# A change to a kernel

A Trainium2 kernel in Tile for eight cores. Each change is traced through the code before it is run; then its result is given, and at the end why.

## The inputs

From the reference program:

~~~python
D_MODEL = 1024
BATCH = 1
SEQ = 1024
DEPTH = 1
DEC_BATCH = 1
DEC_SEQ = 1024
PAST_LEN = 128
HEAD_DIM = 64
A_GROUPS = ((128, 1), (512, 4), (2048, 16))
A_HEADS_PER_GROUP = 4
A_HEADS = A_HEADS_PER_GROUP * len(A_GROUPS)
A_WIDTH = A_HEADS * HEAD_DIM
A_OUT = A_HEADS_PER_GROUP * HEAD_DIM
A_QBLOCK = 64
B_HEADS = 8
B_WIDTH = B_HEADS * HEAD_DIM
GRID_W = 64
NA_ROWS = 8
NA_COLS = 16
NA_QROWS = 8
NA_QCOLS = 16
ROPE_THETA = 500000.0
ROPE_DIMS = HEAD_DIM // 4
D_FF = 4 * D_MODEL
IN_COLS = 3 * A_WIDTH + 3 * B_WIDTH + 2 * D_MODEL
LN_EPS = 1e-5
DEEPNORM_ALPHA = (2.0 * DEPTH) ** 0.25
DEEPNORM_BETA = (8.0 * DEPTH) ** -0.25
NEG_INF = -1e30
kernel_name = "hybrid_dilated_neighbourhood_encoder"
_drawn_inputs = setup_float32
def setup_float32(seed: int = 0) -> dict:
    key = jax.random.key(0)
    ks = jax.random.split(key, 16)
    def nrm(k, shape, scale):
        return jax.random.normal(k, shape, jnp.float32) * scale
    return {
        'x_prompt': nrm(ks[0], (BATCH, SEQ, D_MODEL), 1.0),
        'x_sample': nrm(ks[1], (DEC_BATCH, DEC_SEQ, D_MODEL), 1.0),
        'w_in': nrm(ks[2], (DEPTH, D_MODEL, IN_COLS), D_MODEL ** -0.5),
        'b_gate': nrm(ks[3], (DEPTH, 2, D_MODEL), 0.1),
        'w_branch_a': nrm(ks[4], (DEPTH, A_OUT, D_MODEL), A_OUT ** -0.5),
        'w_branch_b': nrm(ks[5], (DEPTH, B_WIDTH, D_MODEL), B_WIDTH ** -0.5),
        'w_out': nrm(ks[6], (DEPTH, D_MODEL, D_MODEL), DEEPNORM_BETA * D_MODEL ** -0.5),
        'rel_pos_bias': nrm(ks[7], (DEPTH, B_HEADS, 2 * NA_ROWS - 1, 2 * NA_COLS - 1), 0.1),
        'ln1_g': 1.0 + nrm(ks[8], (DEPTH, D_MODEL), 0.02),
        'ln1_b': nrm(ks[9], (DEPTH, D_MODEL), 0.02),
        'w_ff1': nrm(ks[10], (DEPTH, D_MODEL, D_FF), D_MODEL ** -0.5),
        'b_ff1': nrm(ks[11], (DEPTH, D_FF), 0.02),
        'w_ff2': nrm(ks[12], (DEPTH, D_FF, D_MODEL), DEEPNORM_BETA * D_FF ** -0.5),
        'b_ff2': nrm(ks[13], (DEPTH, D_MODEL), 0.02),
        'ln2_g': 1.0 + nrm(ks[14], (DEPTH, D_MODEL), 0.02),
        'ln2_b': nrm(ks[15], (DEPTH, D_MODEL), 0.02),
    }
def setup_float32(seed=0):
    import zlib
    import numpy as np
    out = dict(_drawn_inputs(seed))
    spreads = {}
    factors = {'b_gate': 25.655,
     'rel_pos_bias': 8.0,
     'ln1_g': 7.681,
     'ln1_b': 7.326,
     'b_ff1': 19.572,
     'b_ff2': 120.487,
     'ln2_g': 24.19,
     'ln2_b': 23.892}
    for name, (base, spread) in spreads.items():
        noise = np.random.default_rng([zlib.crc32(name.encode()), seed]).standard_normal(out[name].shape)
        drawn = base * np.exp(spread * noise) if base else spread * noise
        out[name] = jnp.asarray(drawn.astype(out[name].dtype))
    for name, factor in factors.items():
        out[name] = (out[name] * factor).astype(out[name].dtype)
    return out
def setup_inputs():
    return {k: jnp.asarray(v).astype(jnp.bfloat16) for k, v in setup_float32(0).items()}
~~~

## The kernel

This version passes the check below.

~~~python
import numpy as np
import concourse.bass as bass
from concourse import mybir
from concourse.kernels.custom_comms.operand import get_peer_info
from concourse.libnrt import PhysicalAddress, logical_to_physical_core_id
BF = mybir.dt.bfloat16
F32 = mybir.dt.float32
ACT = mybir.ActivationFunctionType
ALU = mybir.AluOpType
NEG = -1e30
ALPHA = 2.0 ** 0.25
EPS = 1e-5
RG = [list(range(8))]
PW = 48
FA = 102
def input_shard_spec():
    return {}
def _np_bf16(a):
    import ml_dtypes
    return np.ascontiguousarray(np.asarray(a, dtype=np.float32).astype(ml_dtypes.bfloat16))
CCOLS = [(0, 23), (8, 31), (24, 31), (40, 24)]
CLO = [8, 0, 0, 0]
def _consts():
    half = 8
    inv = 500000.0 ** (-np.arange(half, dtype=np.float64) / half)
    ang = np.arange(1024, dtype=np.float64)[None, :] * inv[:, None]
    C = np.concatenate([np.cos(ang), np.cos(ang)], 0)
    S = np.concatenate([-np.sin(ang), np.sin(ang)], 0)
    rope = np.concatenate([C, S], 1)
    ident = np.eye(128)
    p = np.arange(128)[:, None]
    kk = np.arange(256)[None, :]
    m0 = np.where(np.abs(kk - 64 - p) <= 64, 0, NEG)
    m1a = np.where(np.abs(kk - p) <= 64, 0, NEG)
    m1b = np.where(np.abs(kk - 128 - p) <= 64, 0, NEG)
    k1 = np.arange(128)[None, :]
    m2 = np.where((k1 % 2) == (p % 2), 0, NEG)
    small = np.concatenate([ident, m0, m1a, m1b, m2, ident[::-1]], 1)
    mb = []
    for Rr in range(2):
        for Cc in range(4):
            r = 8 * Rr + p // 16
            c = 16 * Cc + p % 16
            c0, n = CCOLS[Cc]
            kr = (4 * Rr + np.arange(12))[None, :, None]
            kc = (c0 + np.arange(n))[None, None, :]
            wr = np.clip(r - 4, 0, 8)[:, :, None]
            wc = np.clip(c - 8, 0, 48)[:, :, None]
            ok = (kr >= wr) & (kr < wr + 8) & (kc >= wc) & (kc < wc + 16)
            mb.append(np.where(ok, 0, NEG).reshape(128, -1))
    maskb = np.concatenate(mb, 1)
    return _np_bf16(rope), _np_bf16(small), _np_bf16(maskb)
def kernel(tc, ins, outs):
    nc = tc.nc
    rope_c, small_c, maskb_c = _consts()
    rope_d = nc.inline_tensor(rope_c, name="rope_c")
    small_d = nc.inline_tensor(small_c, name="small_c")
    maskb_d = nc.inline_tensor(maskb_c, name="maskb_c")
    TB = maskb_c.shape[1]
    win = ins["w_in"][0].rearrange("(k p) f -> p k f", p=128)
    stgA = nc.dram_tensor("stgA", [1024, FA], F32)
    stgB = nc.dram_tensor("stgB", [1024, 128], BF)
    vbd = nc.dram_tensor("vbd", [1024, 192], BF)
    rpbd = nc.dram_tensor("rpbd", [2, 24 * PW], BF)
    from contextlib import ExitStack
    es = ExitStack()
    with es:
        P = es.enter_context(tc.tile_pool(name="persist", bufs=1))
        PS = es.enter_context(tc.tile_pool(name="ps", bufs=1, space=bass.MemoryType.PSUM))
        def ps_mm(shape, dt=F32):
            return PS.tile(shape, dt, tag="mm", name="mm", bufs=3)
        def ps_s(shape, dt=F32):
            return PS.tile(shape, dt, tag="s", name="s", bufs=2)
        def ps_t(shape, dt=BF):
            return PS.tile(shape, dt, tag="t", name="t", bufs=3)
        def ps_v(shape, dt=F32):
            return PS.tile(shape, dt, tag="t", name="t", bufs=3)
        small = P.tile([128, 1152], BF, name="small")
        xown = P.tile([128, 2, 1024], BF, name="xown")
        vecs = P.tile([128, 64], F32, name="vecs")
        hb = P.tile([128, 16], F32, name="hb")
        halfc = P.tile([128, 1], F32, name="halfc")
        nc.gpsimd.memset(halfc[:], -0.5)
        x1T = P.tile([128, 8, 256], BF, name="x1T")
        ident = small[:, 0:128]
        m0 = small[:, 128:384]
        m1 = [small[:, 384:640], small[:, 640:896]]
        m2 = small[:, 896:1024]
        J = small[:, 1024:1152]
        M = es.enter_context(tc.tile_pool(name="mid", bufs=1))
        KB = 1024
        wout = M.tile([128, 8, 1024], BF, name="wout", offset=0)
        mergedT = M.tile([128, 8, 256], BF, name="mergedT", offset=16 * KB)
        wbr = M.tile([128, 6, 1024], BF, name="wbr", offset=20 * KB)
        attnT = M.tile([128, 6, 256], BF, name="attnT", offset=32 * KB)
        sg = M.tile([128, 8, 512], BF, name="sg", offset=35 * KB)
        E = ExitStack()
        EP = E.enter_context(tc.tile_pool(name="early", bufs=1))
        WX = E.enter_context(tc.tile_pool(name="wgx", bufs=1))
        E1 = ExitStack()
        EA = E1.enter_context(tc.tile_pool(name="early1", bufs=1, side="right"))
        xT = EA.tile([128, 8, 1024], BF, name="xT")
        wqkv = EA.tile([128, 8, 960], BF, name="wqkv")
        rope = EA.tile([128, 2048], BF, name="rope")
        maskb = EA.tile([128, TB], BF, name="maskb")
        Eb = EA.tile([128, 2, 16 * PW], BF, name="Eb")
        Er = EA.tile([128, 2, 16 * PW], BF, name="Er")
        rp = EA.tile([2, 24, PW], BF, name="rp")
        vBn = EA.tile([128, 8, 192], BF, name="vBn")
        xoT = EP.tile([128, 8, 256], BF, name="xoT")
        Tb = EP.tile([128, 2, TB], BF, name="Tb")
        vecr = EP.tile([64, 128], BF, name="vecr")
        q01 = EP.tile([128, 1024], BF, name="q01")
        kz = [EP.tile([128, 1024], BF, tag=f"u{g}", name=f"kz{g}", bufs=1) for g in range(2)]
        q2 = EP.tile([128, 1024], BF, name="q2")
        k2 = EP.tile([128, 1024], BF, name="k2")
        qB = EP.tile([128, 1024], BF, name="qB")
        kBz = [EP.tile([128, 1024], BF, name=f"kBz{h}") for h in range(2)]
        nc.gpsimd.memset(kz[0][64:128, :], 0.0)
        nc.gpsimd.memset(kz[1][0:64, :], 0.0)
        nc.gpsimd.memset(q2[64:128, :], 0.0)
        nc.gpsimd.memset(k2[64:128, :], 0.0)
        nc.gpsimd.memset(kBz[0][64:128, :], 0.0)
        nc.gpsimd.memset(kBz[1][0:64, :], 0.0)
        vg0 = EP.tile([128, 9, 64], BF, name="vg0")
        vg1 = EP.tile([128, 8, 64], BF, name="vg1")
        vg2 = EP.tile([128, 8, 64], BF, name="vg2")
        vB = [EP.tile([128, 128], BF, name=f"vB{i}") for i in range(16)]
        oA = [EP.tile([128, 8, 34], F32, name=f"oA{g}") for g in range(3)]
        oB = EP.tile([128, 8, 128], BF, name="oB")
        got = {}
        def et(shape, dt, tag, bufs=2):
            return EP.tile(shape, dt, tag=tag, name=tag, bufs=bufs)
        es.enter_context(tc.manual_schedule(engines={mybir.EngineType.SP, mybir.EngineType.PE, mybir.EngineType.DVE, mybir.EngineType.Activation}))
        warm = EP.tile([128, 512], BF, name="warm")
        nc.vector.memset(warm[:], 0.0)
        pws = [ps_s([128, 512]) for _ in range(2)]
        for n in range(13):
            nc.tensor.matmul(pws[n > 6][:], warm[:, 0:128], warm[:], start=True, stop=True)
        woken = EP.tile([128, 1], F32, name="woken")
        nc.vector.memset(rp[:], 0.0)
        nc.vector.memset(rope[:, 0:1024], 1.0)
        nc.vector.memset(rope[:, 1024:2048], 0.0)
        pid = nc.partition_id()
        j = pid % 4
        nc.gpsimd.dma_start(rp[:, 4:19, 8:39], ins["rel_pos_bias"][0, bass.ds(j * 2, 2), :, :])
        nc.gpsimd.dma_start(rpbd[:, :], rp[:].rearrange("h a b -> h (a b)"))
        def ldx(*bounds):
            with tc.If(pid < 4) as br:
                for lo, hi in zip(bounds, bounds[1:]):
                    nc.sync.dma_start_transpose(out=xT[:, :, lo:hi], in_=ins["x_prompt"][0, lo:hi, :])
            with br.Else():
                for lo, hi in zip(bounds, bounds[1:]):
                    nc.sync.dma_start_transpose(out=xT[:, :, lo:hi], in_=ins["x_sample"][0, lo:hi, :])
        def ldq(a, off, n, step, w, eng=nc.sync):
            for i in range(n):
                eng.dma_start(wqkv[:, :, a + i * w:a + (i + 1) * w], win[:, :, bass.ds(j * w + off + i * step, w)])
        if True:
            ldq(0, 0, 2, 256, 64)
            nc.scalar.copy(woken[:], pws[0][:, 0:1])
            ldq(128, 768, 2, 256, 64, nc.scalar)
            ldx(0, 256)
            ldx(256, 384, 512)
            ldq(256, 512, 2, 768, 64)
            ldq(768, 2048, 1, 256, 64)
            ldq(832, 3328, 1, 512, 128)
            for p0 in (0, 64):
                nc.sync.dma_start(rope[p0:p0 + 16, :], rope_d[:, :])
            ldx(512, 768, 1024)
            ldq(640, 1536, 1, 256, 64)
            nc.sync.dma_start(small[:], small_d[:, :])
            ldq(704, 1792, 1, 256, 64)
            ldq(384, 2304, 2, 512, 128)
            for s, nm in enumerate(("x_prompt", "x_sample")):
                nc.sync.dma_start_transpose(out=xoT[:, :, s * 128:(s + 1) * 128], in_=ins[nm][0, bass.ds(pid * 128, 128), :])
            nc.sync.dma_start(vecr[0:16, :], ins["b_gate"][0].rearrange("g (k p) -> (g k) p", p=128))
            nc.sync.dma_start(vecr[16:24, :], ins["ln1_g"][0].rearrange("(k p) -> k p", p=128))
            nc.sync.dma_start(vecr[24:32, :], ins["ln1_b"][0].rearrange("(k p) -> k p", p=128))
            nc.sync.dma_start(vecr[32:64, :], ins["b_ff1"][0].rearrange("(k p) -> k p", p=128))
            nc.sync.dma_start(maskb[:], maskb_d[:, :])
            for h in range(2):
                src = bass.AP(rpbd, h * 24 * PW, [[PW, 8], [1, 16], [1, 16 * PW]])
                nc.sync.dma_start(Er[:, h, :], src)
            wg = [WX.tile([128, 2048], BF, name=f"wg{k}", offset=k * 4 * KB) for k in range(8)]
            def ldg(*ks):
                for k in ks:
                    nc.sync.dma_start(wg[k][:], win[:, k, 3840:5888])
            ldg(0)
        def proj1(hf, jobs, parts=((0, 512),)):
            pss = [ps_mm([128, 512]) for _ in jobs]
            for c, (lo, w) in enumerate(parts):
                for ps, (a, evac) in zip(pss, jobs):
                    for k in range(8):
                        nc.tensor.matmul(ps[:, lo:lo + w], wqkv[:, k, a:a + 128], xT[:, k, hf * 512 + lo:hf * 512 + lo + w],
                                         start=(k == 0), stop=(k == 7))
                        if k == 4:
                            flush()
                    if c == len(parts) - 1:
                        evac(ps, hf)
        pend = []
        spq = []
        filling = []
        exchanged = []
        def flush():
            while pend:
                pend.pop(0)[1]()
        SWAP = list(range(8, 16)) + list(range(8)) + list(range(16, 32))
        def rope_evac(dsts):
            def f(ps, hf):
                sl = slice(hf * 512, (hf + 1) * 512)
                raw = EA.tile([128, 512], BF, tag="raw", name="raw", bufs=2)
                nc.scalar.copy(raw[:], ps[:])
                rot = EA.tile([128, 512], BF, tag="t2", name="t2", bufs=1)
                t1 = EA.tile([128, 512], BF, tag="t1", name="t1", bufs=2)
                def both():
                    nc.vector.tensor_mul(rot[:], rot[:], rope[:, 1024 + hf * 512:1024 + (hf + 1) * 512])
                def put(p0, n, dst, d0):
                    nc.vector.tensor_add(dst[d0:d0 + n, sl], t1[p0:p0 + n, :], rot[p0:p0 + n, :])
                e1 = nc.vector if filling else nc.gpsimd
                work = [lambda: nc.vector.stream_shuffle(rot[:], raw[:], SWAP),
                        lambda: e1.tensor_mul(t1[:], raw[:], rope[:, hf * 512:(hf + 1) * 512]), both]
                work += [lambda d=d: put(*d) for d in dsts]
                for i, w in enumerate(work):
                    pend.append([-2 * i, w])
            return f
        def kB_evac(ps, hf):
            hs = slice(hf * 512, (hf + 1) * 512)
            nc.scalar.copy(kBz[0][0:64, hs], ps[0:64, :])
            nc.scalar.copy(kBz[1][64:128, hs], ps[64:128, :])
        ev01 = [(0, rope_evac([(0, 128, q01, 0)])), (128, rope_evac([(0, 64, kz[0], 0), (64, 64, kz[1], 64)])),
                (256, rope_evac([(0, 64, q2, 0), (64, 64, k2, 0)]))]
        def vB_part(groups):
            for t2 in groups:
                psv = ps_mm([128, 2, 192])
                for t in range(2):
                    for k in range(8):
                        nc.tensor.matmul(psv[:, t, :], xT[:, k, (t2 * 2 + t) * 128:(t2 * 2 + t + 1) * 128],
                                         wqkv[:, k, 768:960], start=(k == 0), stop=(k == 7))
                        if k % 4 == 3:
                            yield 400
                (nc.vector.tensor_copy if filling else nc.scalar.copy)(vBn[:, t2 * 2:t2 * 2 + 2, :], psv[:])
        proj1(0, ev01[0:2], ((0, 256), (256, 128), (384, 128)))
        proj1(0, ev01[2:3])
        for n, _ in enumerate(vB_part((0, 1))):
            if n == 2:
                flush()
        proj1(1, ev01[0:1], ((0, 256), (256, 256)))
        proj1(1, ev01[1:2])
        def vchunk(ps_ap, lhs, a, n):
            for k in range(8):
                nc.tensor.matmul(ps_ap, lhs(k), wqkv[:, k, a:a + n], start=(k == 0), stop=(k == 7))
        psv = ps_mm([128, 8, 64])
        for i in range(1, 8):
            o = 64 + 128 * (i - 1)
            vchunk(psv[:, i, :], lambda k: xT[:, k, o:o + 128], 640, 64)
            if i == 4:
                flush()
        nc.scalar.copy(vg0[:, 1:8, :], psv[:, 1:8, :])
        psv = ps_mm([64, 2, 64])
        for i, o in ((0, 0), (1, 960)):
            vchunk(psv[:, i, :], lambda k: xT[:, k, o:o + 64], 640, 64)
        nc.scalar.copy(vg0[0:64, 0:9:8, :], psv[:])
        filling.append(True)
        def f_v(dst, view, a):
            psv = ps_mm([128, 8, 64])
            for i in range(8):
                for k in range(8):
                    nc.tensor.matmul(psv[:, i, :], view(i, k), wqkv[:, k, a:a + 64], start=(k == 0), stop=(k == 7))
                    if k % 4 == 3:
                        yield 140
            nc.vector.tensor_copy(dst[:], psv[:])
        def f_proj(a, evac, side=None, hfs=(0, 1)):
            for hf in hfs:
                ps = ps_mm([128, 512])
                for k in range(8):
                    nc.tensor.matmul(ps[:], wqkv[:, k, a:a + 128], xT[:, k, hf * 512:(hf + 1) * 512],
                                     start=(k == 0), stop=(k == 7))
                    yield 263
                    if side is not None and k % 4 == 3:
                        next(side, None)
                        yield 200
                evac(ps, hf)
        def q_evac(ps, hf):
            for Cc in range(4):
                nc.scalar.copy(qB[:, (hf * 4 + Cc) * 128:(hf * 4 + Cc + 1) * 128].rearrange("p (r c) -> p r c", c=16),
                               ps[:].rearrange("p (r c) -> p r c", c=64)[:, :, 16 * Cc:16 * Cc + 16])
        def f_vB():
            yield from vB_part((2, 3))
            nc.sync.dma_start(vbd[:, :].rearrange("(t p) f -> p t f", p=128), vBn[:])
            spq.append(lambda: ldg(1))
            spq.append(lambda: nc.sync.dma_start(vg2[:], vbd[:, 0:64].rearrange("(m r) f -> m r f", r=8)))
            spq.extend(lambda k=k: ldg(k) for k in (2, 3))
            def gather(eng, a, Cc):
                c0, n = CCOLS[Cc]
                eng.dma_start(vB[a * 4 + Cc][0:4 * n, :],
                              vbd[:, :].rearrange("(r c) f -> r c f", c=64)[4 * a:4 * a + 4, c0:c0 + n, 64:192])
            for a in range(4):
                for Cc in (0, 2):
                    gather(nc.gpsimd, a, Cc)
            spq.append(lambda: [gather(nc.sync, 0, Cc) for Cc in (1, 3)])
            for a in range(4):
                spq.append(lambda a=a: ldg(4 + a))
            for a in range(1, 4):
                spq.append(lambda a=a: [gather(nc.sync, a, Cc) for Cc in (1, 3)])
            spq.append(lambda: nc.sync.dma_start(wbr[:, 0:2, :], ins["w_branch_a"][0].rearrange("(k p) f -> p k f", p=128)))
            spq.append(lambda: nc.sync.dma_start(wbr[:, 2:6, :], ins["w_branch_b"][0].rearrange("(k p) f -> p k f", p=128)))
            for s, nm in enumerate(("x_prompt", "x_sample")):
                spq.append(lambda s=s, nm=nm: nc.sync.dma_start(xown[:, s, :], ins[nm][0, bass.ds(pid * 128, 128), :]))
        offs = {}
        off = 0
        for Rr in range(2):
            for Cc in range(4):
                offs[(Rr, Cc)] = off
                off += 12 * CCOLS[Cc][1]
        def f_bias():
            for h in range(2):
                for q in range(2):
                    ps = ps_mm([128, 8 * PW])
                    nc.tensor.matmul(ps[:], J, Er[:, h, q * 8 * PW:(q + 1) * 8 * PW], start=True, stop=True)
                    nc.scalar.mul(Eb[:, h, q * 8 * PW:(q + 1) * 8 * PW], ps[:], 8.0)
                    yield
            for Rr in range(2):
                for Cc in range(4):
                    c0, n = CCOLS[Cc]
                    off = offs[(Rr, Cc)]
                    for h in range(2):
                        ev = Eb[:, h, :].rearrange("p (a b) -> p a b", b=PW)
                        ev = ev[:, 4 - 4 * Rr:16 - 4 * Rr, CLO[Cc]:CLO[Cc] + n]
                        nc.gpsimd.tensor_add(Tb[:, h, off:off + 12 * n].rearrange("p (a b) -> p a b", b=n), ev,
                                             maskb[:, off:off + 12 * n].rearrange("p (a b) -> p a b", b=n))
        tg = [EP.tile([128, 8, 64], BF, name=f"tg{g}") for g in range(3)]
        def combine():
            rA = got["A"]
            st = rA[:].bitcast(BF).rearrange("p r (g f) -> p r g f", f=68)
            stf = rA[:].rearrange("p r (g f) -> p r g f", f=34)
            cf = EP.tile([128, 8, 3], F32, name="cf")
            mm_ = EP.tile([128, 8], F32, name="mmx")
            nc.vector.tensor_copy(cf[:], stf[:, :, :, 32])
            nc.vector.tensor_reduce(mm_[:], cf[:], mybir.AxisListType.X, ALU.min)
            nc.vector.tensor_sub(cf[:], mm_[:].unsqueeze(2).to_broadcast([128, 8, 3]), cf[:])
            nc.scalar.activation(cf[:], cf[:], ACT.Exp)
            dn = EP.tile([128, 8, 3], F32, name="dn")
            nc.vector.tensor_mul(dn[:], cf[:], stf[:, :, :, 33])
            ds_ = EP.tile([128, 8], F32, name="ds_")
            nc.vector.tensor_reduce(ds_[:], dn[:], mybir.AxisListType.X, ALU.add)
            nc.vector.reciprocal(ds_[:], ds_[:])
            nc.vector.tensor_mul(cf[:], cf[:], ds_[:].unsqueeze(2).to_broadcast([128, 8, 3]))
            for g in range(3):
                nc.vector.tensor_mul(tg[g][:], st[:, :, g, 0:64], cf[:, :, g].unsqueeze(2).to_broadcast([128, 8, 64]))
            nc.vector.tensor_add(tg[0][:], tg[0][:], tg[1][:])
            nc.vector.tensor_add(tg[0][:], tg[0][:], tg[2][:])
        def transposes_A():
            for s in range(2):
                pt = ps_s([128, 2, 128], BF)
                for k in range(2):
                    nc.tensor.transpose(pt[:, k, :], tg[0][:, 4 * s + 2 * k:4 * s + 2 * k + 2, :].rearrange("p a b -> p (a b)"), ident)
                nc.scalar.mul(attnT[:, 0:2, s * 128:(s + 1) * 128], pt[:], 0.5)
        def transposes_B():
            rB = got["B"]
            for s in range(2):
                pt = ps_t([128, 4, 128], BF)
                for k in range(4):
                    got["trB"] = nc.tensor.transpose(pt[:, k, :], rB[:, 4 * s + k, :], ident).ins.name
                nc.vector.tensor_scalar(attnT[:, 2:6, s * 128:(s + 1) * 128], pt[:], 0.5, None, ALU.mult)
        def f_xo():
            pvv = ps_t([128, 64], BF)
            nc.tensor.transpose(pvv[:], vecr[:], ident[0:64, 0:64])
            nc.vector.tensor_copy(vecs[:], pvv[:])
            nc.vector.tensor_scalar(hb[:], vecs[:, 0:16], 0.5, None, ALU.mult)
            yield 70
        def f_gates():
            for f in range(8):
                if f == 7:
                    transposes_A()
                ps = ps_mm([128, 512])
                for g in range(2):
                    if f == 7 and g == 1:
                        assert exchanged
                        transposes_B()
                    for k in range(8):
                        nc.tensor.matmul(ps[:, g * 256:(g + 1) * 256], wg[k][:, g * 1024 + f * 128:g * 1024 + (f + 1) * 128],
                                         xoT[:, k, :], start=(k == 0), stop=(k == 7))
                        if k % 2 == 1:
                            yield 270
                def tanh(f=f, ps=ps):
                    for g in range(2):
                        nc.scalar.activation(sg[:, f, g * 256:(g + 1) * 256], ps[:, g * 256:(g + 1) * 256], ACT.Tanh,
                                             bias=hb[:, g * 8 + f:g * 8 + f + 1], scale=0.5)
                pend.append([1, tanh])
                if f == 4:
                    combine()
        bias = f_bias()
        fillers = [
            ("vB", f_vB()),
            ("vg1", f_v(vg1, lambda i, k: xT[:, k, :].rearrange("p (s r) -> p r s", r=4)[:, i // 2, 128 * (i % 2):128 * (i % 2) + 128], 704)),
            ("qk2", f_proj(256, ev01[2][1], None, (1,))),
            ("xo", f_xo()),
            ("qB", f_proj(384, q_evac, bias)),
            ("kB", f_proj(512, kB_evac, bias)),
            ("gates", f_gates()),
        ]
        done = set()
        seen = set()
        credit = [0.0]
        def step():
            name, gen = fillers[0]
            try:
                c = next(gen)
                for p in pend:
                    p[0] += 1
                for p in [p for p in pend if p[0] > 3]:
                    pend.remove(p)
                    p[1]()
                return c
            except StopIteration:
                done.add(name)
                fillers.pop(0)
                return 0
        def fill(ns):
            credit[0] += ns
            while fillers and credit[0] > 0:
                credit[0] -= step()
        def require(*names):
            if all(n in seen for n in names):
                return
            seen.update(names)
            while not all(n in done for n in names):
                step()
            flush()
        turn = [0]
        def block(q, k, mask, nk, chunks, fin, den, byd=False):
            c = {}
            def s1():
                turn[0] += den is None
                ps = (ps_mm if den is None and turn[0] % 3 == 0 else ps_s)([128, nk])
                nc.tensor.matmul(ps[:], q(), k(), start=True, stop=True)
                st = ps
                negm = et([128, 1], F32, "negm", 4)[:, 0:1] if den is None else den[0]
                nc.vector.tensor_tensor_reduce(out=st[:, 0:nk], in0=ps[:], in1=mask, scale=-0.125, scalar=3e38,
                                               op0=ALU.add, op1=ALU.min, accum_out=negm)
                pb = EA.tile([128, 256], BF, tag="pbA", name="pbA", bufs=5) if byd else et([128, 384], BF, "pb", 3)
                d = et([128, 1], F32, "den", 4)[:, 0:1] if den is None else den[1]
                nc.scalar.activation(pb[:, 0:nk], st[:, 0:nk], ACT.Exp, scale=-1.0, bias=negm, accum_out=d)
                c["pb"], c["d"] = pb, d
            def s2():
                pb = c["pb"]
                if byd:
                    c["ptb"] = EA.tile([128, 2, 128], BF, tag="ptbA", name="ptbA", bufs=5)
                    nc.sync.dma_start_transpose(out=c["ptb"][:], in_=pb[:])
                    return
                pt = ps_t([128, 3, 128], BF)
                ptb = et([128, 3, 128], BF, "ptb", 3)
                cpy = nc.vector.tensor_copy
                o = 0
                for ci, (n, v) in enumerate(chunks):
                    nc.tensor.transpose(pt[0:n, ci, :], pb[:, o:o + n], ident)
                    o += n
                if all(ch[0] == chunks[0][0] for ch in chunks):
                    n = chunks[0][0]
                    cpy(ptb[0:n, 0:len(chunks), :], pt[0:n, 0:len(chunks), :])
                else:
                    for ci, (n, v) in enumerate(chunks):
                        cpy(ptb[0:n, ci, :], pt[0:n, ci, :])
                c["ptb"] = ptb
            def s3():
                pv = ps_v([128, 64])
                for ci, (n, v) in enumerate(chunks):
                    nc.tensor.matmul(pv[:], c["ptb"][0:n, ci, :], v, start=(ci == 0), stop=(ci == len(chunks) - 1))
                fin(pv, c["d"])
            return s1, s2, s3, byd
        left = [8, 8, 8]
        def finA(g, i):
            def f(pv, d):
                nc.scalar.copy(oA[g][:, i, 0:32].bitcast(BF), pv[:])
                left[g] -= 1
                if left[g] == 0:
                    if g == 0:
                        nc.gpsimd.dma_start(stAv[0].rearrange("(b p) f -> p b f", p=128), oA[0][:])
                    elif g == 1:
                        for h in range(2):
                            nc.sync.dma_start(stAv[1][512 * h:512 * h + 512, :].rearrange("(p r) f -> p r f", r=4),
                                                oA[1][:].rearrange("p (r h) f -> p h r f", h=2)[:, h])
                    else:
                        nc.sync.dma_start(stAv[2].rearrange("(p i) f -> p i f", i=8), oA[2][:])
                        exchange_A()
            return f
        def exchange_A():
            rA = got["A"] = EP.tile([128, 8, FA], F32, tag="u0", name="rA", bufs=1)
            with tc.collective(replica_groups=RG, shared_outs=[rA[:]], sems=1) as cc:
                (recv,) = cc.sems
                inc = cc.remote_dma_broadcast_einops(rA[:], stgA[:, :], remote_sem=recv, rearrange="R (S p) f -> S p R f")
                cc.wait_inc(recv, inc, acquire=[rA[:]])
        def stA(g, i):
            return (oA[g][:, i, 32:33], oA[g][:, i, 33:34])
        def finB(i, h):
            def f(pv, d):
                rc = et([128, 1], F32, "rc", 4)
                nc.vector.reciprocal(rc[:], d)
                nc.scalar.mul(oB[:, i, 64 * h:64 * h + 64], pv[:], rc[:, 0:1])
                if h == 1:
                    Rr, Cc = i // 4, i % 4
                    dst = stgB[:, :].rearrange("(r c) f -> r c f", c=64)[8 * Rr:8 * Rr + 8, 16 * Cc:16 * Cc + 16, :]
                    nc.sync.dma_start(dst, oB[:, i, :])
            return f
        stAv = [stgA[:, g * 34:(g + 1) * 34] for g in range(3)]
        q1v = q01[:].rearrange("p (s r) -> p r s", r=4)
        k1v = kz[1][:].rearrange("p (s r) -> p r s", r=4)
        q2v = q2[:].rearrange("p (m r) -> p r m", r=8)
        k2v = k2[:].rearrange("p (m r) -> p r m", r=8)
        qBv = qB[:].rearrange("p (b q) -> p b q", q=128)
        kBv = [kBz[h][:].rearrange("p (r c) -> p r c", c=64) for h in range(2)]
        jobs = []
        for i in range(8):
            lo, hi = max(0, 128 * i - 64), min(1024, 128 * i + 192)
            ch = [(64 if c in (0, 8) else 128, vg0[0:64 if c in (0, 8) else 128, c, :]) for c in (i, i + 1)]
            mo = lo - (128 * i - 64)
            jobs.append(((), block(lambda i=i: q01[:, 128 * i:128 * i + 128], lambda lo=lo, hi=hi: kz[0][:, lo:hi],
                                   m0[:, mo:mo + hi - lo], hi - lo, ch, finA(0, i), stA(0, i), i in (1, 2, 3, 4, 5)), 670))
        for i in range(8):
            r, h = i // 2, i % 2
            jobs.append((("vg1",) if i < 7 else ("vg1", "qk2"), block(lambda r=r, h=h: q1v[:, r, 128 * h:128 * h + 128], lambda r=r: k1v[:, r, :], m1[h], 256,
                                         [(128, vg1[:, 2 * r, :]), (128, vg1[:, 2 * r + 1, :])], finA(1, i), stA(1, i)), 670))
        for i in range(8):
            jobs.append((("vB", "qk2"), block(lambda i=i: q2v[:, i, :], lambda i=i: k2v[:, i, :], m2, 128,
                                               [(128, vg2[:, i, :])], finA(2, i), stA(2, i)), 670))
        for Rr in range(2):
            for Cc in range(4):
                c0, n = CCOLS[Cc]
                i = Rr * 4 + Cc
                for h in range(2):
                    o = offs[(Rr, Cc)]
                    ch = [(4 * n, vB[(Rr + a) * 4 + Cc][0:4 * n, 64 * h:64 * h + 64]) for a in range(3)]
                    jobs.append((("vB", "qB", "kB", "xo"),
                                 block(lambda h=h, i=i: qBv[:, i, :],
                                       lambda h=h, Rr=Rr, c0=c0, n=n: kBv[h][:, 4 * Rr:4 * Rr + 12, c0:c0 + n],
                                       Tb[:, h, o:o + 12 * n], 12 * n, ch, finB(i, h), None), 430))
        def ldf(k, h, eng):
            return eng.dma_start(wff1[k][:, h * 2048:(h + 1) * 2048], ins["w_ff1"][0, k * 128:(k + 1) * 128, h * 2048:(h + 1) * 2048])
        e1_open = True
        N = len(jobs)
        late = {}
        for i, jb in enumerate(jobs):
            late.setdefault(i + (7 if jb[1][3] else 3), []).append(jb[1][2])
        for i in range(N + 3):
            w = jobs[min(i, N - 1)][2]
            if i < N:
                require(*jobs[i][0])
                if i == 24:
                    while len(spq) > 4:
                        spq.pop(0)()
                if i >= 24 and e1_open:
                    e1_open = False
                    for _ in range(4):
                        step()
                    E1.close()
                    F1C = ExitStack()
                    F1 = F1C.enter_context(tc.tile_pool(name="ff1", bufs=1, side="right", reuse_waits="tile"))
                    wff1 = [F1.tile([128, 4096], BF, name=f"wff1_{k}") for k in range(8)]
                if i in (31, 34):
                    h = slice(0, 4) if i == 31 else slice(4, 8)
                    nc.scalar.dma_start(wout[:, h, :], ins["w_out"][0].rearrange("(k p) f -> p k f", p=128)[:, h, :])
                jobs[i][1][0]()
                if jobs[i][1][3]:
                    jobs[i][1][1]()
                for _ in range(min(len(spq), 2 if i > 5 else 0)):
                    spq.pop(0)()
            fill(w / 2)
            if 0 <= i - 2 < N and not jobs[i - 2][1][3]:
                jobs[i - 2][1][1]()
            fill(w / 2)
            for s3 in late.get(i, ()):
                s3()
        rB = got["B"] = EP.tile([128, 8, 128], BF, tag="u1", name="rB", bufs=1)
        with tc.collective(replica_groups=RG, shared_outs=[rB[:]], sems=1) as cc:
            (recv,) = cc.sems
            inc = cc.remote_dma_broadcast_einops(rB[:], stgB[:, :], remote_sem=recv, rearrange="R (S p) f -> S p R f")
            cc.wait_inc(recv, inc, acquire=[rB[:]])
        exchanged.append(True)
        require("gates")
        flush()
        for h in range(2):
            for k in range(8):
                d = ldf(k, h, nc.sync)
                if h == 0 and k == 0:
                    tc.add_manual_dep(d.ins, got["trB"], mybir.DependencyInfo(mybir.DependencyClass.Sync, mybir.DependencyReason.DATA),
                                      reason="the exchange goes first")
        tms = [P.tile([128, 256], BF, name=f"tm{i}") for i in range(2)]
        tms += [M.tile([128, 256], BF, name=f"tm{2 + i}", offset=43 * KB + 512 * i) for i in range(2)]
        def branch(s, f):
            ps = (ps_mm if f % 2 else ps_s)([128, 256])
            fs = slice(f * 128, (f + 1) * 128)
            ts = slice(s * 128, (s + 1) * 128)
            for k in range(2):
                nc.tensor.matmul(ps[:, 0:128], wbr[:, k, fs], attnT[:, k, ts], start=(k == 0), stop=(k == 1))
            for k in range(2, 6):
                nc.tensor.matmul(ps[:, 128:256], wbr[:, k, fs], attnT[:, k, ts], start=(k == 2), stop=(k == 5))
            tm = tms[(8 * s + f) % 4]
            nc.vector.scalar_tensor_tensor(tm[:].rearrange("p (g t) -> p g t", g=2), sg[:, f, :].rearrange("p (g s t) -> p s g t", g=2, s=2)[:, s],
                                           1.0, ps[:].rearrange("p (g t) -> p g t", g=2), ALU.add, ALU.mult)
            nc.gpsimd.tensor_add(mergedT[:, f, ts], tm[:, 0:128], tm[:, 128:256])
        for f in range(8):
            branch(0, f)
        for f in range(4):
            branch(1, f)
        E.close()
        L = es.enter_context(tc.tile_pool(name="late", bufs=1, reuse_waits="tile"))
        wff2 = [L.tile([128, 4, 1024], BF, name=f"wff2_{k}") for k in range(8)]
        gb = L.tile([128, 5, 1024], BF, name="gb")
        z = [L.tile([128, 1024], F32, name=f"z{s}") for s in range(2)]
        xh = [L.tile([128, 1024], BF, name=f"xh{s}") for s in range(2)]
        def lt(shape, dt, tag, bufs=2):
            return L.tile(shape, dt, tag=tag, name=tag, bufs=bufs)
        for q in range(8):
            nc.sync.dma_start(wff2[q][:], ins["w_ff2"][0, q * 512:(q + 1) * 512, :].rearrange("(k p) f -> p k f", p=128))
        for i, nm in enumerate(["ln1_g", "ln1_b", "b_ff2", "ln2_g", "ln2_b"]):
            nc.sync.dma_start(gb[:, i, :], ins[nm][0:1, :].to_broadcast([128, 1024]))
        def ln_stats(stt):
            mv = lt([128, 2], F32, "mv")
            nc.vector.bn_aggr(mv[:], stt[:].rearrange("p a b -> p (a b)"))
            rs = lt([128, 1], F32, "rs")
            nc.vector.tensor_scalar(rs[:], mv[:, 1:2], EPS, None, ALU.add)
            nc.gpsimd.tensor_tensor(rs[:], rs[:], halfc[:], ALU.pow)
            return mv, rs
        stts = [lt([128, 3, 6], F32, f"stt{s}", 1) for s in range(2)]
        lnv = {}
        def wo(s, h, mid=None):
            for i, c0, n in ([(0, 0, 512)], [(1, 512, 256), (2, 768, 256)])[h]:
                ps = ps_mm([128, n])
                hs = slice(c0, c0 + n)
                for k in range(8):
                    nc.tensor.matmul(ps[:], mergedT[:, k, s * 128:(s + 1) * 128], wout[:, k, hs], start=(k == 0), stop=(k == 7))
                if i == 1 and mid is not None:
                    mid()
                nc.vector.scalar_tensor_tensor(z[s][:, hs], xown[:, s, hs], ALPHA, ps[:], ALU.mult, ALU.add)
                if s == 0:
                    nc.vector.bn_stats(stts[s][:, i, :], z[s][:, hs])
                elif i == 2:
                    for i, c0, n in ((0, 0, 512), (1, 512, 256), (2, 768, 256)):
                        nc.vector.bn_stats(stts[s][:, i, :], z[s][:, c0:c0 + n])
            if h == 1:
                lnv[s] = ln_stats(stts[s])
        def norm(s):
            mv, rs = lnv[s]
            if s == 1:
                nc.vector.tensor_scalar(xh[s][:], z[s][:], mv[:, 0:1], rs[:, 0:1], ALU.subtract, ALU.mult)
                return
            nm = lt([128, 1], F32, "nm")
            nc.vector.scalar_tensor_tensor(nm[:], mv[:, 0:1], -1.0, rs[:], ALU.mult, ALU.mult)
            nc.vector.tensor_scalar(xh[s][:, 0:512], z[s][:, 0:512], mv[:, 0:1], rs[:, 0:1], ALU.subtract, ALU.mult)
            nc.scalar.activation(xh[s][:, 512:1024], z[s][:, 512:1024], ACT.Identity, bias=nm[:, 0:1], scale=rs[:, 0:1])
        def x1t(s):
            onA = (2, 5, 7) if s == 0 else (3, 6)
            lst = [[k for k in range(8) if k not in onA], list(onA)]
            pts = [ps_t([128, len(q), 128], BF) for q in lst]
            loc = {k: pts[i][:, q.index(k), :] for i, q in enumerate(lst) for k in q}
            for k in range(8):
                nc.tensor.transpose(loc[k], xh[s][:, k * 128:(k + 1) * 128], ident)
            for k in range(8):
                if k in onA:
                    nc.scalar.activation(x1T[:, k, s * 128:(s + 1) * 128], loc[k], ACT.Identity, bias=vecs[:, 24 + k:25 + k], scale=vecs[:, 16 + k:17 + k])
                else:
                    nc.vector.tensor_scalar(x1T[:, k, s * 128:(s + 1) * 128], loc[k], vecs[:, 16 + k:17 + k], vecs[:, 24 + k:25 + k], ALU.mult, ALU.add)
        def ff1(f, t0, n):
            ps = ps_mm([128, n])
            for k in range(8):
                nc.tensor.matmul(ps[:], wff1[k][:, f * 128:(f + 1) * 128], x1T[:, k, t0:t0 + n], start=(k == 0), stop=(k == 7))
            rl = lt([128, 256], BF, "rl", 3)
            nc.scalar.activation(rl[:, 0:n], ps[:], ACT.Relu, bias=vecs[:, 32 + f:33 + f])
            (nc.gpsimd if n == 128 and t0 == 0 else nc.vector).tensor_mul(hidT[:, f, t0:t0 + n], rl[:, 0:n], rl[:, 0:n])
        wo(0, 0)
        for f in range(4, 8):
            branch(1, f)
        wo(0, 1)
        norm(0)
        wo(1, 0)
        wo(1, 1, lambda: x1t(0))
        hidT = M.tile([128, 32, 256], BF, name="hidT", offset=20 * KB)
        xr = [M.tile([128, 1024], F32, name=f"xr{s}", offset=(36 + 4 * s) * KB) for s in range(2)]
        NF = 12
        norm(1)
        for f in range(NF):
            if f == NF - 4:
                x1t(1)
            ff1(f, 0, 128)
        for f in range(NF):
            ff1(f, 128, 128)
        for f in range(NF, 32):
            ff1(f, 0, 256)
        nc.vector.scalar_tensor_tensor(gb[:, 1, :], gb[:, 1, :], ALPHA, gb[:, 2, :], ALU.mult, ALU.add)
        nc.gpsimd.tensor_mul(xr[0][:], xh[0][:], gb[:, 0, :])
        nc.vector.scalar_tensor_tensor(xr[0][:], xr[0][:], ALPHA, gb[:, 1, :], ALU.mult, ALU.add)
        F1C.close()
        GP = es.enter_context(tc.tile_pool(name="gat", bufs=1, side="right", reuse_waits="tile"))
        gat = [GP.tile([128, 8, 1024], BF, name=f"gat{s}") for s in range(2)]
        gbs = {1: gb, 2: M.tile([128, 5, 512], BF, name="gbh", offset=0), 4: M.tile([128, 5, 256], BF, name="gbq", offset=5 * KB)}
        xq = M.tile([128, 1024], BF, name="xq", offset=8 * KB)
        stq = [M.tile([128, 6, 6], F32, name=f"stq{i}", offset=10 * KB + 512 * i) for i in range(2)]
        stc = [M.tile([128, 2, 6], F32, name=f"stc{i}", offset=11 * KB + 128 * i) for i in range(2)]
        stx = [M.tile([128, 2, 4, 6], F32, name=f"stx{i}", offset=12 * KB + 512 * i) for i in range(2)]
        blk = M.tile([128, 4, 6], F32, name="blk", offset=13 * KB)
        G = M.tile([128, 128], F32, name="G", offset=14 * KB)
        epsc = M.tile([128, 1], F32, name="epsc", offset=13 * KB + 512)
        nc.gpsimd.memset(epsc[:], EPS)
        nc.gpsimd.memset(blk[:], 0.0)
        for q in range(4):
            nc.gpsimd.memset(blk[32 * q:32 * q + 32, q, :], 1.0)
        nc.gpsimd.tensor_add(G[:, 0:64], ident[:, 0:64], ident[:, 64:128])
        nc.gpsimd.tensor_add(G[:, 96:128], G[:, 0:32], G[:, 32:64])
        for q in range(3):
            nc.gpsimd.tensor_copy(G[:, 32 * q:32 * q + 32], G[:, 96:128])
        xrd = M.tile([128, 256], BF, name="xrd", offset=15 * KB + 512)
        GROUPS = [(0, 32, 4, 0), (32, 32, 4, 256), (64, 64, 2, 512)]
        for nq in (2, 4):
            T, W = 128 // nq, 1024 // nq
            for q in range(nq):
                nc.vector.tensor_copy(gbs[nq][T * q:T * q + T, :, :], gb[T * q:T * q + T, :, W * q:W * q + W])
        for t0, T, nq, o in GROUPS:
            W = 1024 // nq
            for q in range(nq):
                nc.sync.dma_start(xq[T * q:T * q + T, o:o + W], xh[1][t0:t0 + T, W * q:W * q + W])
        for t0, T, nq, o in GROUPS:
            cs = slice(o, o + 1024 // nq)
            nc.gpsimd.tensor_mul(xr[1][:, cs], xq[:, cs], gbs[nq][:, 0, :])
            nc.vector.scalar_tensor_tensor(xrd[:] if t0 == 32 else xr[1][:, cs], xr[1][:, cs], ALPHA, gbs[nq][:, 1, :], ALU.mult, ALU.add)
        with tc.collective(replica_groups=RG, shared_outs=[gat[0][:], gat[1][:]], sems=5) as cc:
            def send(i, pieces, acq):
                recv = cc.sems[i]
                for arm in tc.SwitchCoreId([mybir.EngineType.Pool], n=128):
                    rank = arm.logical % 8
                    base = arm.logical - rank
                    phys = [PhysicalAddress.from_phys(logical_to_physical_core_id(base + r, 0)) for r in range(8)]
                    peer = [get_peer_info(phys[r], phys[0]) for r in range(8)]
                    if rank == 0:
                        if i == 0:
                            cc.wait_entry_barrier(synchronizes=[])
                        cc.wait_inc(recv, sum(bin(peer[r].peer_dma_mask).count("1") for r in range(1, 8)), acquire=[acq])
                    else:
                        me = peer[rank]
                        cc.remote_dma_fused([bass.RemoteDMATransfer(dma_engine_mask=me.peer_dma_mask, pieces=[
                            ([bass.Src(src)], [bass.Dst(dst[:, rank, :], rid=me.peer_routing_id, pnc=me.peer_pid, write_sem=recv.sem)])
                            for src, dst in pieces])])
            def stats2(mv):
                sd = lt([128, 1], F32, "sd")
                nc.scalar.activation(sd[:], mv[:, 1:2], ACT.Sqrt, bias=epsc[:, 0:1])
                return sd
            def out_ln(s, mv, zs, cols, gq, src=None):
                sd = stats2(mv)
                rs = lt([128, 1], F32, "rs")
                for j, (a, n) in enumerate(cols):
                    hs = slice(zs + a, zs + a + n)
                    nc.vector.scalar_tensor_tensor(z[s][:, hs], z[s][:, hs] if src is None else src, mv[:, 0:1], gq[:, 3, a:a + n], ALU.subtract, ALU.mult)
                    if j == 0:
                        nc.vector.reciprocal(rs[:], sd[:])
                    nc.vector.scalar_tensor_tensor(xh[s][:, hs], z[s][:, hs], rs[:, 0:1], gq[:, 4, a:a + n], ALU.mult, ALU.add)
            for c0, n in ((0, 512), (512, 384), (896, 128)):
                ps = ps_mm([128, n])
                for f in range(32):
                    nc.tensor.matmul(ps[:], hidT[:, f, 0:128], wff2[f // 4][:, f % 4, c0:c0 + n], start=(f == 0), stop=(f == 31))
                nc.vector.tensor_add(z[0][:, c0:c0 + n], ps[:], xr[0][:, c0:c0 + n])
                w = 256 if c0 == 0 else 128
                for q in range(n // w):
                    nc.vector.bn_stats(stq[0][:, (q if c0 == 0 else c0 // 128 - 2 + q), :], z[0][:, c0 + q * w:c0 + (q + 1) * w])
            mv = lt([128, 2], F32, "mv")
            nc.vector.bn_aggr(mv[:], stq[0][:].rearrange("p a b -> p (a b)"))
            out_ln(0, mv, 0, [(0, 512), (512, 512)], gb)
            for h in range(2):
                hs = slice(512 * h, 512 * h + 512)
                send(h, [(xh[0][:, hs], gat[0][:, :, hs])], gat[0][:, :, hs])
                nc.scalar.dma_start(outs[0][0, 0:128, hs], xh[0][:, hs], cond=pid < 1)
                nc.sync.dma_start(outs[0][0, 128:1024, hs].rearrange("(r p) f -> p r f", p=128), gat[0][:, 1:8, hs], cond=pid < 1)
            def ff2(t0, T, nq, o, c0, n, mid=None, at=20):
                W = 1024 // nq
                ps = ps_mm([128, n])
                if t0 == 32:
                    for q in range(nq):
                        nc.tensor.matmul(ps[T * q:T * q + T, :], ident[:, T * q:T * q + T], xrd[:], start=True, stop=False)
                for f in range(32):
                    if f == at and mid is not None:
                        mid()
                    for q in range(nq):
                        nc.tensor.matmul(ps[T * q:T * q + T, :], hidT[:, f, 128 + t0:128 + t0 + T],
                                         wff2[f // 4][:, f % 4, W * q + c0:W * q + c0 + n], start=(f == 0 and t0 != 32), stop=(f == 31))
                if t0 == 32:
                    return ps[:]
                zs = slice(o + c0, o + c0 + n)
                nc.vector.tensor_add(z[1][:, zs], ps[:], xr[1][:, zs])
                return z[1][:, zs]
            def finish(t0, T, nq, o, mv, src=None):
                W = 1024 // nq
                out_ln(1, mv, o, [(0, W)], gbs[nq], src)
                send({0: 2, 64: 3, 32: 4}[t0], [(xh[1][T * q:T * q + T, o:o + W], gat[1][t0:t0 + T, :, W * q:W * q + W]) for q in range(nq)], gat[1][t0:t0 + T, :, :])
                for q in range(nq):
                    eng = nc.sync if q % 2 == 0 else nc.scalar
                    eng.dma_start(outs[1][0, t0:t0 + T, W * q:W * q + W], xh[1][T * q:T * q + T, o:o + W], cond=pid < 1)
                nc.sync.dma_start(outs[1][0, 128:1024, :].rearrange("(r p) f -> p r f", p=128)[t0:t0 + T], gat[1][t0:t0 + T, 1:8, :], cond=pid < 1)
            def share(j, i, pst):
                nc.tensor.matmul(pst[:, 24 * i:24 * i + 24], G[:], stx[j][:, i, :, :].rearrange("p a b -> p (a b)"), start=True, stop=True)
            def quarter(j, mid=None):
                zz = ff2(*GROUPS[j], 0, 256, mid)
                nc.vector.bn_stats(stc[j][:, 0, :], zz)
                nc.vector.tensor_mul(stx[j][:, 0, :, :], blk[:], stc[j][:, 0:1, :].to_broadcast([128, 4, 6]))
                return zz
            def close(j, src):
                pst = ps_v([128, 24])
                share(j, 0, pst)
                mv = lt([128, 2], F32, "mv")
                nc.vector.bn_aggr(mv[:], pst[:])
                finish(*GROUPS[j], mv, src)
            quarter(0)
            st = stq[1]
            for i, (c0, n) in enumerate(((0, 384), (384, 128))):
                zz = ff2(*GROUPS[2], c0, n, (lambda: close(0, None)) if i == 0 else None)
                nc.vector.bn_stats(st[:, i, :], zz)
                for h in range(2):
                    nc.vector.tensor_copy(st[64 * h:64 * h + 64, 2 + i, :], st[64 - 64 * h:128 - 64 * h, i, :])
            mv = lt([128, 2], F32, "mv")
            nc.vector.bn_aggr(mv[:], st[:, 0:4, :].rearrange("p a b -> p (a b)"))
            finish(*GROUPS[2], mv)
            close(1, quarter(1))
~~~

## The check

Each version is built for the chip and then run in the instruction-level simulator with its race detector on. The run must end, and the outputs must be finite and agree with the reference within bounds. A version can fail by a data race, a semaphore race, a deadlock, NaN or inf, wrong values, a read of memory that it has not written, or a refusal by the build. The simulator fills memory that was never written with NaN and refuses most reads of bytes that still belong to an earlier tile. Tile gives a tile its slot at its first write; tiles of one tag take their slots in the order in which the code first writes them, while other ready work may be reordered; a deadlock over slots is found when the kernel is built.

## Change 1, to the kernel above

~~~diff
--- before.py
+++ after.py
@@ -438,14 +438,14 @@
                 negm = et([128, 1], F32, "negm", 4)[:, 0:1] if den is None else den[0]
                 nc.vector.tensor_tensor_reduce(out=st[:, 0:nk], in0=ps[:], in1=mask, scale=-0.125, scalar=3e38,
                                                op0=ALU.add, op1=ALU.min, accum_out=negm)
-                pb = EA.tile([128, 256], BF, tag="pbA", name="pbA", bufs=5) if byd else et([128, 384], BF, "pb", 3)
+                pb = EA.tile([128, 256], BF, tag="pbA", name="pbA", bufs=6) if byd else et([128, 384], BF, "pb", 3)
                 d = et([128, 1], F32, "den", 4)[:, 0:1] if den is None else den[1]
                 nc.scalar.activation(pb[:, 0:nk], st[:, 0:nk], ACT.Exp, scale=-1.0, bias=negm, accum_out=d)
                 c["pb"], c["d"] = pb, d
             def s2():
                 pb = c["pb"]
                 if byd:
-                    c["ptb"] = EA.tile([128, 2, 128], BF, tag="ptbA", name="ptbA", bufs=5)
+                    c["ptb"] = EA.tile([128, 2, 128], BF, tag="ptbA", name="ptbA", bufs=6)
                     nc.sync.dma_start_transpose(out=c["ptb"][:], in_=pb[:])
                     return
                 pt = ps_t([128, 3, 128], BF)
@@ -515,7 +515,7 @@
             ch = [(64 if c in (0, 8) else 128, vg0[0:64 if c in (0, 8) else 128, c, :]) for c in (i, i + 1)]
             mo = lo - (128 * i - 64)
             jobs.append(((), block(lambda i=i: q01[:, 128 * i:128 * i + 128], lambda lo=lo, hi=hi: kz[0][:, lo:hi],
-                                   m0[:, mo:mo + hi - lo], hi - lo, ch, finA(0, i), stA(0, i), i in (1, 2, 3, 4, 5)), 670))
+                                   m0[:, mo:mo + hi - lo], hi - lo, ch, finA(0, i), stA(0, i), i in (1, 2, 3, 4, 5, 6)), 670))
         for i in range(8):
             r, h = i // 2, i % 2
             jobs.append((("vg1",) if i < 7 else ("vg1", "qk2"), block(lambda r=r, h=h: q1v[:, r, 128 * h:128 * h + 128], lambda r=r: k1v[:, r, :], m1[h], 256,
~~~

### Trace

1. Hunk 1 alters `bufs=5` to `bufs=6` for tag `pbA` in pool `early1` (SBUF, right side, [128,256] bf16, 512 bytes per partition per slot) and the same for tag `ptbA` ([128,2,128] bf16, 512 bytes). Hunk 2 adds i = 6 to the group-0 jobs whose `byd` is true, so block 6 transposes its probabilities by `nc.sync.dma_start_transpose` instead of the tensor engine. No semaphore or PSUM tag is renamed; block 6 no longer takes a `t` PSUM tile in s2, nor a `pb` or `ptb` slot.

2. Shapes for i = 6: `lo = max(0, 704) = 704`, `hi = min(1024, 960) = 960`, so nk = 256. The activation writes `pb[:, 0:256]`, the whole tile, so the DMA reads no unwritten byte. The chunks are c = 6 and c = 7, neither in (0, 8), so both have n = 128. Had i been 7, `hi` would be 1024 and nk 192; 7 is not in the tuple. The closing line is `lo, hi = max(0, 128 * i - 64), min(1024, 128 * i + 192)`.

3. Is the DMA transpose legal and laid out as s3 expects? Input [128,256] bf16, output [128,2,128]: chunk ci holds columns 128·ci onward, transposed, and s3 reads `c["ptb"][0:n, ci, :]` with n = 128. The Trainium skill's DMA page asks for HWDGE, a 2-byte dtype, a partition multiple of 16 and an SBUF destination; `nc.sync` and bf16 meet these. Blocks 1 to 5 have identical shapes.

4. Schedule: `late.setdefault(i + (7 if jb[1][3] else 3), [])` puts s3 of job 6 at trip 13. Jobs 1 to 5 have s3 at trips 8 to 12; job 7 at 10, job 8 at 11, job 9 at 12, job 10 at 13. At trip 13 the list is appended in job order: job 6, then job 10. s2 for job 6 is emitted at trip 6, immediately after s1, and the `not jobs[i - 2][1][3]` guard skips it at trip 8. Thus `c["ptb"]` is set before s3.

5. Can slots deadlock? Six `byd` blocks with six slots each in `pbA` and `ptbA`: every tile gets its own slot and none waits on a release. With five slots the sixth pb would be written at trip 6 while job 1's DMA at trip 1 releases its slot; the sixth ptb would wait on job 1's s3, issued at trip 8, behind SP's queue at trip 6. Six slots remove that.

6. Does the ordering of group 0's exit change? `left[0]` reaches zero at the last finA(0, ·). Before, the last was job 5 at trip 12; after, job 6 at 13. The `stgA` DMA then goes out on gpsimd, after all eight blocks. `oA[0][:, i, 32:33]` and `33:34` were written in s1. `exchange_A` fires when group 2's last s3 is run, job 23 at trip 26, well after 13. Tile tracks `stgA` writes against the collective's read.

7. Does EA close safely? `E1.close()` is at trip 24; the last `pbA`/`ptbA` use is trip 13. `F1` uses `reuse_waits="tile"` over the same right-side region, and the wff1 DMAs come after the gates.

8. Space: growth is 512 + 512 = 1,024 bytes per partition in EA. EA: xT 16,384; wqkv 15,360; rope 4,096; maskb: widths 23+31+31+24 = 109, ×12×2 = 2,616 columns, 5,232 bytes; Eb and Er 3,072 each; rp 2,304; vBn 3,072; raw 2,048; t2 1,024; t1 2,048; pbA and ptbA 6,144. Sum 63,856.

9. The left side: persist: small 2,304, xown 4,096, vecs 256, hb 64, halfc 4, x1T 4,096, two tm 1,024, about 11,850. Mid reaches 44 KiB during this phase, though hidT at 20 KiB and xr end at 44 KiB: 45,056. wgx: 32 KiB, 32,768. Early: xoT 4,096; Tb 10,464; vecr 256; q01, kz, q2, k2, qB, kBz eight at 2,048 = 16,384; the `u0` and `u1` slots are sized to the maximum: rA 8·102·4 = 3,264, so u0 adds 1,216; vg 1,152+1,024+1,024; vB 4,096; oA 3,264; oB 2,048; warm 1,024; pb 2,304; ptb 2,304; tg 3,072; small tiles about 500. Sum near 54,200.

10. Total: 63,856 + 11,850 + 45,056 + 32,768 + 54,200 is about 207,730, against ≈208 KiB = 212,992 usable. Padding of small tiles (some dozen `negm`, `den`, `rc`, `woken`, `cf`) to 32 bytes adds only hundreds of bytes. About 5 KiB remains, so 1,024 bytes more fits.

11. SP stream: job 6's transpose waits on job 6's Exp. The `spq` DMAs behind it, popped at trip 6 (`2 if i > 5`), come later on SP; Exp depends on q01, kz and mask, loaded earlier on SP. `q01` for columns 768–895 comes from half 1, already projected and flushed before the fillers. No cycle. All transposes are on SP, one stream.

12. No fault was found. The riskiest access is the s3 read of job 6's `ptb` at trip 13, closed by its own slot (`bufs=6`) and Tile's dependency on the DMA. A pass is forecast, with space the residual doubt.

Verdict before the run: it passes the check (chance of passing: 88 in 100).

### Result

The version passed the check.

## Why change 1 passed

A near version read memory that it had not written, or went out of bounds:

~~~text
concourse.bass_interp.WorkerFailure: Worker process crashed during simulation: 1 (exit code 1), 2 (exit code 1), 3 (exit code 1), 4 (exit code 1), 5 (exit code 1), 6 (exit code 1), 7 (exit code 1), 8 (exit code 1)
Worker 1 raised RuntimeError: Attempt to read data for sbuf tensor pbA_497 (id: 87) accessed memory that's partially uninitialized
(The other workers' errors are in this exception's `raised`, and on stderr.)
~~~

From that version to this one:

~~~diff
--- before.py
+++ after.py
@@ -516,5 +516,5 @@
             mo = lo - (128 * i - 64)
             jobs.append(((), block(lambda i=i: q01[:, 128 * i:128 * i + 128], lambda lo=lo, hi=hi: kz[0][:, lo:hi],
-                                   m0[:, mo:mo + hi - lo], hi - lo, ch, finA(0, i), stA(0, i), i in (0, 1, 2, 3, 4, 5)), 670))
+                                   m0[:, mo:mo + hi - lo], hi - lo, ch, finA(0, i), stA(0, i), i in (1, 2, 3, 4, 5, 6)), 670))
         for i in range(8):
             r, h = i // 2, i % 2
~~~

The easiest place to break is the full-tile read in `nc.sync.dma_start_transpose(out=c["ptb"][:], in_=pb[:])`: it reads all 256 columns, while the Exp writes only `pb[:, 0:nk]`. So a block may go by DMA only if nk is 256. The line that decides it is `lo, hi = max(0, 128 * i - 64), min(1024, 128 * i + 192)`: for i = 6 it gives 704 and 960, hence nk = 256, and both chunks hold 128 rows, as the two 128-column slices of `ptb` require.

The near version selected `(0, 1, 2, 3, 4, 5)`. For i = 0 the bounds are 0 and 192, so columns 192 to 255 of its `pbA` tile were never written. The message says that a read of `pbA_497` met "memory that's partially uninitialized"; block 0 is the reader, being the only one of the six whose nk is below 256. The differing line trades 0 for 6 and nothing else.

The rule comes from the code and the message: a whole-tile read by a DMA needs a whole-tile write first. The sixth block has its own slot in each tag, since both have `bufs=6`.

On a chip. No chip run of this version is shown, and a pass in the simulator leaves that open.

The trace in hindsight. The forecast was right. Step 2 decided it: 960 − 704 = 256, "the whole tile, so the DMA reads no unwritten byte". It tested the edge at 7 (1024 − 832 = 192) but not block 0, the edge that the near version hit. Step 4's trips recount correctly: job 6 finishes at 13. Steps 8 to 10 recount to about 207,730 bytes, leaving about 5,100 of about 208 KiB; how the pools are placed is not printed, so that sum rests partly on a guess. The pass settles the space doubt and the slot-deadlock doubt, the latter found when the kernel is built. One detail of step 11 is false: `q01` and `kz` are not loaded on SP but projected by the tensor engine, and the weights of `kz` come by `nc.scalar` in `ldq(128, 768, 2, 256, 64, nc.scalar)`; its conclusion stands, since all of these loads are issued before the blocks begin.

To carry over. When one more block is moved to a path that reads a whole tile, compute the width that block actually writes, especially for the first and last blocks, where clamped bounds make it shorter.
